# A change to a kernel

A Trainium2 kernel in raw Bass. Each change is traced through the code before it is run; then its result is given, and at the end why.

## The inputs

From the reference program:

~~~python
D_MODEL = 1024
BATCH = 1
SEQ = 256
DEPTH = 2
CTX_LEN = 256
GRID_W = 64
MLA_HEADS = 8
QK_NOPE_DIM = 64
QK_ROPE_DIM = 32
QK_HEAD_DIM = QK_NOPE_DIM + QK_ROPE_DIM
V_HEAD_DIM = 64
Q_LORA_RANK = 256
KV_LORA_RANK = 128
MLA_OUT = MLA_HEADS * V_HEAD_DIM
CONV_DIM = 512
CONV_K = 3
IN_SPLITS = [Q_LORA_RANK,
             Q_LORA_RANK + KV_LORA_RANK,
             Q_LORA_RANK + KV_LORA_RANK + QK_ROPE_DIM,
             Q_LORA_RANK + KV_LORA_RANK + QK_ROPE_DIM + CONV_DIM,
             Q_LORA_RANK + KV_LORA_RANK + QK_ROPE_DIM + 2 * CONV_DIM]
D_IN = Q_LORA_RANK + KV_LORA_RANK + QK_ROPE_DIM + 3 * CONV_DIM
KV_COL_START = Q_LORA_RANK
KV_COL_END = Q_LORA_RANK + KV_LORA_RANK + QK_ROPE_DIM
MIX_WIDTH = MLA_OUT + CONV_DIM
D_FF = 2816
N_MOD = 9
ROPE_BASE = 10000.0
EPS = 1e-6
Q_BLOCK = 128
ATTN_SCALE = 1.0 / math.sqrt(QK_HEAD_DIM)
HEAD_DIM = 64
ROPE_THETA = 10000.0
NEG_INF = -1e30
NA_HEADS = 8
NA_WIN_H = 8
NA_WIN_W = 16
DIFF_HEADS = 4
SWA_BLOCK = 128
def setup_inputs(seed=0):
    out = dict(first_inputs(seed))
    for name, value in second_inputs(seed + 1).items():
        if name != "x":
            out[name + "_2"] = value
    return out
def setup_inputs(seed=0):
    import zlib
    import numpy as np
    out = dict(_drawn_inputs(seed))
    spreads = {}
    factors = {'ctx': 3.274,
     'b_ada': 2.979,
     'q_norm_w': 8.0,
     'kv_norm_w': 8.0,
     'norm1_g_2': 5.319,
     'norm2_g_2': 4.097,
     'na_rpb_2': 8.0,
     'diff_lambda_2': 4.436,
     'diff_subln_g_2': 4.998,
     'swa_sink_2': 8.0}
    for name, (base, spread) in spreads.items():
        noise = np.random.default_rng([zlib.crc32(name.encode()), seed]).standard_normal(out[name].shape)
        drawn = base * np.exp(spread * noise) if base else spread * noise
        out[name] = __import__('jax').numpy.asarray(drawn.astype(out[name].dtype))
    for name, factor in factors.items():
        out[name] = (out[name] * factor).astype(out[name].dtype)
    return out
~~~

## The kernel

This version passes the check below. Parts that the changes do not touch are left out, as marked.

~~~python
from contextlib import ExitStack
from functools import lru_cache
import concourse.bass as bass
import numpy as np
from concourse import mybir
F32 = mybir.dt.float32
F32R = mybir.dt.float32r
U32 = mybir.dt.uint32
BF16 = mybir.dt.bfloat16
ALU = mybir.AluOpType
ACT = mybir.ActivationFunctionType
AX = mybir.AxisListType.X
P = 128
D = 1024
KC = D // P
TL, TC = 256, 256
T = TL + TC
LAT, CTX = slice(0, TL), slice(TL, T)
# ... lines 19 to 22 left out
HEADS = 8
QK, NOPE, ROPE, VD = 96, 64, 32, 64
QRANK, KVRANK = 256, 128
CONV = 512
CC = CONV // P
# ... lines 28 to 36 left out
GRID = 64
NA_H, NA_W = 8, 16
HD = 64
DIFF_H = 4
# ... lines 41 to 50 left out
UNIT = 2048
BANKS = 8
PAIRS = NKEYS // 2
SUB = 8
BLOCK = 16
GROUP = 8
UP_BANKS = (0, 1, 6)
KEY_BANK, TURN_BANK = 2, 7
# ... lines 59 to 61 left out
def param_layout():
    sizes = dict(
        bias=NA_H * 6 * GRID, q_norm=2 * 2, kv_norm=2, conv_w=2 * 3 * CC, final1=KC, norm1=2 * KC, norm2=2 * KC, final2=KC,
        lam=4 * HD, subln=1, sink=SWA_Q,
        cos1=TL, sin1=TL, cos2=TL, sin2=TL, near=GRID, band=2 * P, iota=P, starts=TOPK,
        ident=P, norm_w=2 * 3 * KC, b_ada=2 * MOD1 * KC, b_mod=2 * MOD2 * KC, cond1=KC * 2)
    at, out = 0, {}
# ... lines 69 to 72 left out
def streams():
# ... lines 74 to 76 left out
    peer = lambda l: [(f"peer_q_{l}", 8, UNIT), (f"peer_keys_{l}", 1, UNIT), (f"up_{l}", PAIRS, UNIT), (f"down_{l}", PAIRS, UNIT)]
# ... lines 78 to 80 left out
ORDER = {0: (3, 2, 0, 1), 1: (0, 1)}
# ... lines 82 to 88 left out
def routing_units(l):
    tile, between, blocks = (16, 2, DENSE[0] // BLOCK) if l == 0 else (28, 4, DENSE[1] // BLOCK)
    first = tile * len(ORDER[l])
# ... lines 92 to 97 left out
def routing_panels(l):
    tiles, gates, rest = routing_units(l)
    keys, picks, up, p = [0], {}, {}, 4
# ... lines 101 to 145 left out
    before = [k for k in range(q) if row_buffer(k) == row_buffer(q)]
# ... lines 147 to 149 left out
    before = row_before(q)[0]
# ... lines 151 to 167 left out
    before = 0 if l == 0 else NKEYS - len(split_beside(0))
# ... lines 169 to 176 left out
class Plan:
    def __init__(self):
# ... lines 179 to 203 left out
        for l, name in ((0, "even"), (1, "odd")):
# ... lines 205 to 213 left out
            keys, picks, up, behind = routing_panels(l)
            tiles = routing_units(l)[0]
            for j in range(len(tiles)):
                self.key_unit[l, j] = self.use(name, f"peer_keys_{l}", 0, UNIT, 16 + keys[j] + 3)
                first = 0 if j == 0 else tiles[j - 1][keys_at(l, j - 1)] // 2
# ... lines 219 to 248 left out
class Steps:
    def __init__(self, eng, sem):
        self.eng, self.sem, self.n = eng, sem, 0
    def count(self, ins):
        ins.then_inc(self.sem, 1)
        self.n += 1
    def wait(self):
        self.eng.wait_ge(self.sem, self.n)
    def link(self, ins):
        self.count(ins)
        self.wait()
def first_places():
    at, out = 0, []
    for first, last, width in PAIR_BLOCKS:
# ... lines 263 to 265 left out
def wait_for(eng, sem, value):
    if value > 0:
        eng.wait_ge(sem, value)
# ... lines 269 to 271 left out
def build(nc, d, out_dram, stop=None):
    plan = Plan()
    lay, n_params = param_layout()
    with ExitStack() as ctx:
        sb = lambda name, shape: ctx.enter_context(nc.sbuf_tensor(name, shape, F32))
        sem = lambda name: ctx.enter_context(nc.semaphore(name))
# ... lines 278 to 280 left out
        def high_low(name, shape, at, floats=0):
# ... lines 282 to 285 left out
        work, work_at = placed("work", [P, WORK])
# ... lines 287 to 300 left out
        ps = [ctx.enter_context(nc.psum_tensor(f"bank{b}", [P, 512], F32)) for b in range(BANKS)]
        gates_dram = nc.dram_tensor("gates", [T // BLOCK, P, NKEYS * BLOCK], F32, kind="Internal").ap()
# ... lines 303 to 322 left out
        ident, iota = param("ident"), param("iota")
        turn_iota = ps[TURN_BANK][:, 3 * P:]
        neg_lam, lam_tmp, sub_gain = small[:, 0:1], small[:, 1:8], small[:, 8:9]
# ... lines 326 to 328 left out
        row_max, neg_max, row_sum, row_inv, sink_exp = (small[:, 16 + 8 * i:24 + 8 * i] for i in range(5))
# ... lines 330 to 334 left out
        panel_done = sem("panel_done")
# ... lines 336 to 346 left out
        x_added, summed, inverse_ready, table_ready = sem("x_added"), sem("summed"), sem("inverse_ready"), sem("table_ready")
        normed = sem("normed")
# ... lines 349 to 358 left out
        silu_ready, pair_free = sem("silu_ready"), sem("pair_free")
        bank_free, keys_copied = sem("bank_free"), sem("keys_copied")
        context_copied, values_copied = sem("context_copied"), sem("values_copied")
# ... lines 362 to 367 stand in the diff
        sub_squared, sub_rooted, sub_scaled = sem("sub_squared"), sem("sub_rooted"), sem("sub_scaled")
        keys_scored, keys_read, picks_ready = sem("keys_scored"), sem("keys_read"), sem("picks_ready")
        softmax_in, softmax_out, routed_copied = sem("softmax_in"), sem("softmax_out"), sem("routed_copied")
# ... lines 371 to 401 left out
        for i, (kind, name, s) in enumerate(stages):
            if kind in ("norm", "final"):
                before = stages[i - 1][0]
                s["order"] = (2, 3, 4, 5, 7, 6, 0, 1) if name == "odd_norm" else tuple(range(KC))
                s["sum_bank"], s["scale_bank"] = (7, 4) if name == "final2" else (2, 5) if before == "peer" else (5, 4) if before == "final" else (7, 6)
                s["before"], s["joined"] = before, before in ("ffn", "mix", "even", "odd")
                s["pooled"] = name == "odd_norm"
                s["sums"] = 2 if s["joined"] else 3 if s["pooled"] else KC
                if kind == "norm":
# ... lines 411 to 417 stand in the diff
        h_high = high_low("h_high", [P, KC, T], work_at, high_at)
        in_high = high_low("in_high", [P, 2, UNIT], work_at, high_at + KC * T)
# ... lines 420 to 434 left out
        probs, turned = take(4, T), take(4, 4, P)
# ... lines 436 to 439 left out
        mla_q, mla_k = take(HEADS, T), take(HEADS, T)
        mix_h_high = high_low("mix_h_high", [P, KC, T], work_at, shared_at)
        mix_w_high = high_low("mix_w_high", [P, 2, UNIT], work_at, shared_at + KC * T)
        mla_v = take(4, CONV)
# ... lines 444 to 461 left out
        na_q, na_k, na_v = take(4, T), take(4, T), take(4, CONV)
        df_q, df_k, df_v = take(4, T), take(4, T), take(4, CONV)
# ... lines 464 to 468 left out
        sub_rows = take(2 * DIFF_H, 2, P)
# ... lines 470 to 472 left out
        sw_q, sw_k, sw_v = take(8, TL), take(2, T), take(4, 256)
# ... lines 474 to 489 left out
        def proj_panel(name):
            return plan.panel0[name] + dict(mix_0=32, mix_1=32, even=24, odd=14)[name]
# ... lines 492 to 594 left out
        def weight_unit(name, s, k):
            if name[:3] == "ffn":
                return plan.in_unit[name][k]
            first = dict(mix="in_{}", even="even_in", odd="odd_in", peer="peer_q_{}")[name.split("_")[0]]
            return plan.unit0[first.format(s.get("l"))] + k
        def squares_of(name, s, k):
# ... lines 601 to 605 left out
            if not s["joined"]:
                t = s.get("t", TL)
                return work[:, k % (2 * T // t) * t:k % (2 * T // t) * t + t]
# ... lines 609 to 616 stand in the diff
            jobs, dsts = [], []
# ... lines 618 to 624 stand in the diff
            jobs, dsts, subs = [], [], []
            regions = ((0, slice(0, T), range(4)), (TL, CTX, range(2, 4)))
            for n0, keys, kbs in regions:
                for hd in range(DIFF_H):
# ... lines 629 to 641 stand in the diff
            jobs = []
            for hd in SWA_ORDER:
# ... lines 644 to 650 stand in the diff
                return rope_a, rope_b
            v = (df_v if name == "even" else sw_v).rearrange("p a b -> p (a b)")[:, 0:4 * TL]
            v = v.rearrange("p (a b c) -> p a b c", a=2, b=2)
# ... lines 654 to 656 left out
        def step_at(i):
            return 2 * (i // 4) + i % 2, i % 4 // 2
        def back_slot(p):
# ... lines 660 to 675 stand in the diff
        job_lists = {}
        for kind, name, s in stages:
            if kind == "mix":
                job_lists[name] = mla_jobs(s["t"])
            elif kind == "even":
                job_lists[name] = even_jobs()
            elif kind == "odd":
                job_lists[name] = odd_jobs()
        at = {}
        for i, (kind, name, s) in enumerate(stages):
# ... lines 686 to 715 left out
            if kind == "peer":
                nt = s["t"] // P
                counts["peer"] += 1
                counts["ptile"] += nt
                counts["rtile"] += DENSE[s["l"]] // P
                counts["free"] += 16
            if name in job_lists:
# ... lines 723 to 730 stand in the diff
            first = lay["ident"][0]
            sp.dma_start(params[:, first:], d["params"][:, first:]).then_inc(params_loaded, 16)
            sp.dma_start(x[:, :, LAT], d["x"]).then_inc(x_loaded, 16)
            sp.dma_start(x[:, :, CTX], d["ctx"]).then_inc(x_loaded, 16)
# ... lines 735 to 743 left out
            def peer_loads(name, l, t):
                nt, b0, t0, p0 = t // P, at[name]["peer"], at[name]["ptile"], plan.panel0[name]
# ... lines 746 to 755 left out
                def load_gelu(m):
                    sp.wait_ge(gelu_stored[m % 2], 16 * (b0 * PAIRS // 2 + m // 2 + 1))
                    dst = gelu_nears[l] if m % 4 < 2 else gelu_far
                    sp.dma_start(dst[:, m % 2, :, 0:t], gelu_dram[m, :, :, 0:t]).then_inc(gelu_loaded[m % 4], 16)
                def load_gates(g, half):
                    part = slice(half * blocks // 2, (half + 1) * blocks // 2)
                    src = gates_dram[part, :, g * GROUP * BLOCK:(g + 1) * GROUP * BLOCK].rearrange("b s k -> s b k")
                    sp.dma_start(gates_in(l, g)[:, part].rearrange("p b f k -> p b (f k)"), src).then_inc(gates_loaded[g % 2], 16)
# ... lines 764 to 836 left out
        def barrier(eng, me, k, wait=True):
# ... lines 838 to 842 left out
        def _(pe):
            mm = nc.tensor.matmul
# ... lines 845 to 852 left out
            def first_products(name, s, blocks):
                r0, n0 = at[name]["rounds"], at[name]["normed"] - KC
# ... lines 855 to 1023 left out
            def attention(name, beside_first_scores=lambda: None):
                jobs, dsts, subs = job_lists[name]
                n, m0, ns = 2 * len(jobs), at[name]["tile"], len(subs)
                def scores(i):
                    m, (k, q) = m0 + i, step_at(i)
                    j = jobs[k]
                    wait_for(pe, exp_done, m - 3)
# ... lines 1031 to 1048 stand in the diff
                    pe.wait_ge(turned_copied, turns_before(name, i) + 1)
# ... lines 1050 to 1056 stand in the diff
                            v = jobs[step_at(i - 1 + k)[0]]["v"][kb]
                            o = mm(ps[6 + p % 2][HD * k:HD * k + HD, t * P:t * P + P], v, turned[:, (m0 + i - 1 + k) % 4, kb, :],
                                   start=kb == 0, stop=kb == nb - 1)
                    o.then_inc(outs_done, 1)
                def turn_inverses(p):
                    pe.wait_ge(inverses_ready, 2 * (at[name]["out"] + p - ns) + 2)
                    for t in range(2):
                        inv = row_inv[:, inverses_of(name, p, t)]
                        for k in range(2):
                            o = mm(ps[6 + p % 2][HD * k:HD * k + HD, TL + t * P:TL + t * P + P], inv[:, k:k + 1].to_broadcast([P, HD]),
                                   ident, start=True, stop=True)
                    o.then_inc(inverses_turned, 1)
                def turn_sub(q):
# ... lines 1070 to 1072 left out
                    for t in range(2):
                        o = nc.tensor.transpose(ps[4 + r % 2][:, t * P:t * P + P], sub_rows[:, q, t, :], ident)
                    o.then_inc(probs_turned, 1)
                for i in range(4):
# ... lines 1077 to 1089 stand in the diff
                        if i == back_slot(p):
                            turn_inverses(p)
                            if ns:
                                turn_sub(p - ns)
            def projections(name, u0, specs, f0, p):
                seen = -1
                for u, j0, n, src, cols in specs:
                    pe.wait_ge(bank_free, f0 + p - BANKS + 1)
# ... lines 1098 to 1140 left out
            def mix_stage(name, s):
# ... lines 1142 to 1153 left out
                for c in range(HEADS // 2):
                    pe.wait_ge(bank_free, f0 + p - BANKS + 1)
# ... lines 1156 to 1192 left out
            def peer_stage(name, s):
                l, t, f0 = s["l"], s["t"], at[name]["free"]
                t0, r0 = at[name]["ptile"], at[name]["rtile"]
# ... lines 1196 to 1226 left out
                def gate_half(q):
                    b = q // 2
                    pe.wait_ge(marks_weighted, 2 * g0 + q + 1)
                    for c in range(2):
                        bank = KEY_BANK + 2 * (q % 2) + c
# ... lines 1232 to 1343 left out
        def _(act):
# ... lines 1345 to 1375 left out
            def norm_stage(name, s):
# ... lines 1377 to 1383 left out
                if "next" in s:
# ... lines 1385 to 1388 left out
                    for kc in range(KC):
                        act.wait_ge(scaled_ready, at[name]["scaled"] + kc + 1)
                        for half in range(t // TL):
                            c = slice(half * TL, half * TL + TL)
                            i = A(h[:, kc, c], h[:, kc, c], ACT.Identity, bias=s["shift"][:, kc, half:half + 1],
                                  scale=s["gain"][:, kc, half:half + 1])
# ... lines 1395 to 1398 left out
            def ffn_stage(name, s):
                t, f0, p0 = s["t"], at[name]["ffn"] * FC, plan.panel0[name]
                o0, q0 = at[name]["ffn"] * KC, p0 + 2 * FC
                def round_out(v):
# ... lines 1403 to 1409 left out
                    A(out_part(v), ring[:, u % SLOTS, 0:FH * P], ACT.Copy).then_inc(out_rounded, 1)
                def round_chunk(f):
# ... lines 1412 to 1417 left out
                    A(ffn_high(f)[:, 0:t], ffn_hidden[:, f, 0:t], ACT.Copy).then_inc(ffn_rounded, 1)
# ... lines 1419 to 1442 left out
                for v in range(2, 2 * KC):
                    round_out(v)
                    if v == 3:
                        if name == "ffn2_1":
                            act.wait_ge(lam_sums, 1)
                            A(lam_tmp[:, 2:4], lam_tmp[:, 0:2], ACT.Exp).then_inc(lam_exps, 1)
# ... lines 1449 to 1452 left out
            def round_part(name, kc):
                w = T if name in ("mix_0", "even") else TL
                A(parts_high[name][:, kc, 0:w], h[:, kc, 0:w], ACT.Copy).then_inc(parts_rounded, 1)
            def round_proj(name, dc):
                u = proj_unit(name, dc)
                act.wait_ge(slot_full[u % SLOTS], 16 * (u // SLOTS + 1))
                if dc >= proj_buffers(name):
                    act.wait_ge(panel_done, proj_panel(name) + dc - proj_buffers(name) + 1)
                A(proj_weights(name, dc), ring[:, u % SLOTS, dc % 2 * D:dc % 2 * D + D], ACT.Copy).then_inc(proj_rounded, 1)
            def out_stage(name):
                nb = proj_buffers(name)
# ... lines 1464 to 1466 left out
                for k in range(KC):
                    if k + nb < KC:
                        round_proj(name, k + nb)
                    square_behind(name, k)
            def attention(name):
                jobs, dsts, subs = job_lists[name]
                n, m0, ns = 2 * len(jobs), at[name]["tile"], len(subs)
                def exp(i):
                    m, job = m0 + i, step_at(i)[0]
# ... lines 1476 to 1486 stand in the diff
                    if i >= 4:
                        act.wait_ge(outs_done, outs_before(name, i - 4) + 1)
                    act.wait_ge(probs_turned, r + 1)
                    A(turned[:, m % 4, 0:nb, :], ps[4 + r % 2][:, 0:nb * P].rearrange("p (a b) -> p a b", b=P), ACT.Copy)\
                        .then_inc(turned_copied, 1)
                def copy_inverses(p):
                    act.wait_ge(inverses_turned, at[name]["out"] + p - ns + 1)
                    if p - ns >= 2:
                        act.wait_ge(pairs_scaled, at[name]["out"] + p - ns - 1)
                    A(rows_of(name)[:, p % 2].rearrange("p a b -> p (a b)"), ps[6 + p % 2][:, TL:2 * TL], ACT.Copy).then_inc(inverses_copied, 1)
                def copy_sub(q):
                    r = turns_before_sub(name, q)
# ... lines 1499 to 1505 stand in the diff
                        .then_inc(sub_squared, 1)
                pairs, before = parts_of(name)
                exp(0)
                exp(1)
                for i in range(n + 5):
# ... lines 1511 to 1523 stand in the diff
                        act.wait_ge(sub_squared, 2 * ns)
                        A(sub_root, sub_root, ACT.Sqrt, bias=eps[:, 0:1], scale=1.0 / P).then_inc(sub_rooted, 1)
# ... lines 1526 to 1531 left out
                    for p in range(ns, n // 4):
                        if i == back_slot(p) + 3:
                            for kc in pairs.get(p - ns, ()):
                                if ns:
                                    act.wait_ge(turned_copied, turns_before_sub(name, p - ns) + 1)
                                act.wait_ge(pairs_scaled, at[name]["out"] + p - ns + 1)
                                round_part(name, kc)
            def root(name, k, dst, panel, bank, cols, width):
                act.wait_ge(panel_done, plan.panel0[name] + panel + 1)
                A(dst, ps[bank][:, 0:cols], ACT.Sqrt, bias=eps[:, 0:1], scale=1.0 / width).then_inc(root_ready, 1)
            def mix_stage(name, s):
# ... lines 1543 to 1545 left out
                for c, (src, cols, p) in enumerate(((mla_cq[:, 0], t, 0), (mla_cq[:, 1], t, 1), (mla_ckv, T, 2))):
                    act.wait_ge(bank_free, f0 + p + 1)
                    A(mla_sq[:, c, 0:cols], src[:, 0:cols], ACT.Square).then_inc(squares_ready, 1)
                round_unit(name, s, 5)
                root(name, 0, mla_rq[:, 0:t], 8, 8 % BANKS, t, QRANK)
                root(name, 1, mla_rkv[:, :], 9, 9 % BANKS, T, KVRANK)
                for k in range(6, 8):
                    round_unit(name, s, k)
                if t == T:
# ... lines 1555 to 1561 stand in the diff
                    act.wait_ge(panel_done, plan.panel0[name] + p + 1)
                    i = A(mla_k[0:NOPE, hd, :], ps[p % BANKS][half, :], ACT.Copy)
                    if hd % 2:
                        i.then_inc(keys_copied, 1)
                for tt in range(4):
                    act.wait_ge(panel_done, plan.panel0[name] + 28 + tt + 1)
                    A(mla_v[:, tt, :], ps[(28 + tt) % BANKS][:, :], ACT.Copy).then_inc(values_copied, 1)
# ... lines 1569 to 1575 left out
            def peer_stage(name, s):
# ... lines 1577 to 1579 left out
                keys, picked, up, behind = routing_panels(l)
                tiles, gates, rest = routing_units(l)
                gelu_out, gate_tile, down_high = gelu_parts[l], gate_tiles[l], down_highs[l]
                def round_up(n):
# ... lines 1584 to 1587 left out
                    A(up_high[:, n % 3, :], ring[:, u % SLOTS, n % 2 * D:n % 2 * D + D], ACT.Copy).then_inc(up_rounded, 1)
# ... lines 1589 to 1594 left out
                def copy_keys(tt):
                    for b in range(4):
                        act.wait_ge(panel_done, p0 + 16 + keys[tt] + b + 1)
                        A(sc[:, 4 * b:4 * b + 4, :].rearrange("p a b -> p (a b)"), ps[KEY_BANK + b][:, :], ACT.Copy).then_inc(keys_scored, 1)
                def copy_gates(q):
# ... lines 1600 to 1602 left out
                    for c in range(2 * (q % 2), 2 * (q % 2) + 2):
                        act.wait_ge(gates_done, 4 * (g0 + b) + c + 1)
                        A(gate_tile[:, b % 2, :, 4 * c:4 * c + 4], ps[KEY_BANK + c][:, :].rearrange("p (t k) -> p k t", k=P),
                          ACT.Copy).then_inc(gates_copied, 1)
# ... lines 1607 to 1705 left out
        def _(dve):
            V = nc.vector
            steps = Steps(dve, dve_step)
            link = steps.link
# ... lines 1710 to 1801 left out
            def norm_stage(name, s):
                t, tiles = s.get("t", TL), s.get("t", TL) // P
                r = ps[s["scale_bank"]][:, 0:t]
                first = s["before"] == "mods"
# ... lines 1806 to 1824 left out
                else:
                    dst = x if name == "final1" else h
# ... lines 1827 to 1897 left out
            def split_part(name, kc):
                w = T if name in ("mix_0", "even") else TL
                dve.wait_ge(parts_rounded, at[name]["parts"] + parts_order(name).index(kc) + 1)
                V.tensor_tensor(h_low[:, kc, 0:w], h[:, kc, 0:w], parts_high[name][:, kc, 0:w].bitcast(F32), ALU.subtract)\
                    .then_inc(parts_split, 1)
            def split_proj(name, dc):
                slot, w = proj_unit(name, dc) % SLOTS, slice(dc % 2 * D, dc % 2 * D + D)
                dve.wait_ge(proj_rounded, at[name]["parts"] + dc + 1)
                V.tensor_tensor(ring_low[:, slot, w], ring[:, slot, w], proj_weights(name, dc).bitcast(F32), ALU.subtract)\
                    .then_inc(proj_split, 1)
            def add_outs(name, gate, t):
                for dc in range(KC):
                    join_squares(name, dc - 1)
                    dve.wait_ge(panel_done, proj_panel(name) + dc + 1)
# ... lines 1912 to 1914 left out
            def attention(name, beside_first_scores=lambda: None):
                jobs, dsts, subs = job_lists[name]
                n, m0, ns = 2 * len(jobs), at[name]["tile"], len(subs)
# ... lines 1918 to 1924 stand in the diff
                        if kind == "na":
                            add = param("bias", h=NA_H, i=6, c=GRID)[:, hd, 2 - 2 * t:6 - 2 * t, :].rearrange("p i c -> p (i c)")
# ... lines 1927 to 1951 stand in the diff
                    if name == "odd":
                        link(V.tensor_tensor(row_sum[:, at_k], row_sum[:, at_k], sink_exp[:, at_k], ALU.add))
                    V.reciprocal(row_inv[:, at_k], row_sum[:, at_k]).then_inc(inverses_ready, 1)
                def scale_pair(p):
                    dve.wait_ge(outs_done, outs_before(name, 4 * p + 2) + 1)
                    dve.wait_ge(inverses_copied, at[name]["out"] + p - ns + 1)
                    V.tensor_tensor(dsts[p - ns], ps[6 + p % 2][:, LAT], rows_of(name)[:, p % 2].rearrange("p a b -> p (a b)"), ALU.mult)\
                        .then_inc(pairs_scaled, 1)
                def scale_sub(q):
                    for t in range(2):
                        o = V.tensor_scalar(sub_rows[:, q, t, :], sub_rows[:, q, t, :], sub_root[:, q, t:t + 1], None, ALU.mult)
# ... lines 1963 to 1965 left out
                    maximum(i)
                beside_first_scores()
# ... lines 1968 to 1976 stand in the diff
                    if ns and i == 4 * ns + 4:
                        dve.wait_ge(sub_rooted, 1)
                        link(V.reciprocal(sub_root, sub_root))
                    if i % 4 == 0 and ns <= i // 4 - 1 < 2 * ns:
                        scale_sub(i // 4 - 1 - ns)
# ... lines 1982 to 1994 left out
            def rope(name, p, rows, quarter, cos, sin, scale=1.0):
                k = p % 2
                a, b = rope_of(name)
                src = ps[p % BANKS][rows, LAT]
                steps.wait()
                V.stream_shuffle(b[rows, k], src, swapped(quarter)).then_inc(dve_step, 1)
                steps.n += 1
                steps.count(V.scalar_tensor_tensor(a[rows, k], src, scale, cos[rows, :], ALU.mult, ALU.mult))
                steps.wait()
                link(V.scalar_tensor_tensor(b[rows, k], b[rows, k], scale, sin[rows, :], ALU.mult, ALU.mult))
                return a[:, k], b[:, k]
            def arrived(name, p):
                dve.wait_ge(panel_done, plan.panel0[name] + p + 1)
            def mix_stage(name, s):
                l, t, r0 = s["l"], s["t"], at[name]["root"]
                pe_rows = slice(NOPE, QK)
                cos, sin = param("cos1"), param("sin1")
                for p, (dst, cols) in enumerate(((mla_cq[:, 0], t), (mla_cq[:, 1], t), (mla_ckv, T))):
                    arrived(name, p)
                    V.tensor_copy(dst[:, 0:cols], ps[p][:, 0:cols]).then_inc(bank_free, 1)
# ... lines 2015 to 2019 left out
                V.tensor_tensor(mla_kpe[pe_rows, LAT], a[pe_rows], b[pe_rows], ALU.add).then_inc(bank_free, 1)
# ... lines 2021 to 2028 left out
                V.reciprocal(mla_rq[:, 0:t], mla_rq[:, 0:t]).then_inc(bank_free, 1)
                dve.wait_ge(root_ready, r0 + 2)
                V.reciprocal(mla_rkv, mla_rkv).then_inc(bank_free, 1)
# ... lines 2032 to 2037 left out
                for c in range(CC):
                    arrived(name, 10 + 2 * c)
                    V.tensor_copy(mla_gc[:, 0:t], ps[(10 + 2 * c) % BANKS][:, 0:t]).then_inc(bank_free, 1)
                    arrived(name, 11 + 2 * c)
                    dve.wait_ge(bank_free, at[name]["free"] + 11 + 2 * c)
                    V.tensor_tensor(mla_u[:, c, 0:t], mla_gc[:, 0:t], ps[(11 + 2 * c) % BANKS][:, 0:t], ALU.mult).then_inc(bank_free, 1)
# ... lines 2044 to 2046 left out
                steps.wait()
                steps.count(V.tensor_copy(mla_k[pe_rows, :, :], spread(mla_kpe[pe_rows, :], 1, HEADS)))
                for c in range(2):
                    p = 18 + c
# ... lines 2051 to 2057 stand in the diff
                    i.then_inc(bank_free, 1)
# ... lines 2059 to 2065 stand in the diff
                attention(name)
                add_outs(name, s["gate"], t)
            def rotated_chunks(name, s, p, dst, chunks, ctx_too, scale=1.0):
                last = 9 if name == "even" else 5
# ... lines 2070 to 2076 stand in the diff
                    if p % 2 == 0 and unit_behind(p) is not None and unit_behind(p) <= last:
                        split_unit(name, s, unit_behind(p))
                return p
            def copied_panels(name, p, dsts, s=None, shift=0):
                for k, dst in enumerate(dsts):
                    arrived(name, p)
                    src = ps[(p + shift) % BANKS][:, 0:int(np.prod(dst.shape[1:]))]
                    if len(dst.shape) == 3:
                        src = src.rearrange("p (a b) -> p a b", a=dst.shape[1])
                    V.tensor_copy(dst, src).then_inc(bank_free, 1)
# ... lines 2087 to 2090 left out
            def even_stage(name, s):
                attention_params()
                for c in range(4):
                    arrived(name, c)
                    V.tensor_scalar(na_q[:, c, :], ps[c][:, :], HD ** -0.5, None, ALU.mult).then_inc(bank_free, 1)
# ... lines 2096 to 2102 stand in the diff
                split_unit(name, s, 11)
                p = copied_panels(name, p, [df_v[:, c, :] for c in range(2)])
                steps.wait()
                attention(name, lambda: copied_panels(name, p, [df_v[:, c, :] for c in range(2, 4)]))
                add_outs(name, s["gate"], T)
            def odd_stage(name, s):
# ... lines 2109 to 2112 left out
                steps.wait()
                attention(name, lambda: copied_panels(name, p, [sw_v[:, c, :] for c in range(2, 4)], shift=2))
                add_outs(name, s["gate"], TL)
            def peer_stage(name, s):
# ... lines 2117 to 2125 left out
                b0, e0, r0 = at[name]["peer"], at[name]["peer"] * NKEYS, at[name]["rtile"]
# ... lines 2127 to 2154 left out
                for j, tt in enumerate(ORDER[l]):
# ... lines 2156 to 2163 left out
                    def top16(vals, idx, src, spare):
# ... lines 2165 to 2168 left out
                        steps.wait()
# ... lines 2170 to 2227 left out
                def marks(q):
# ... lines 2229 to 2232 left out
                    first = first_mark[:, q % 2]
# ... lines 2234 to 2324 left out
        def _(pool):
            G = nc.gpsimd
            steps = Steps(pool, pool_step)
# ... lines 2328 to 2398 left out
def rope_tables(quarter, rows_of):
    t = np.arange(TL)
    inv = np.float32(10000.0) ** (-np.arange(0, 2 * quarter, 2, dtype=np.float32) / np.float32(2 * quarter))
    ar = (t // GRID).astype(np.float32)[None, :] * inv[:, None]
    ac = (t % GRID).astype(np.float32)[None, :] * inv[:, None]
    cos = np.concatenate([np.cos(ar), np.cos(ar), np.cos(ac), np.cos(ac)])
    sin = np.concatenate([-np.sin(ar), np.sin(ar), -np.sin(ac), np.sin(ac)])
# ... lines 2406 to 2460 left out
    na = NA_H * HD
# ... lines 2462 to 2508 left out
    for name, (at, size) in lay.items():
# ... lines 2510 to 2523 left out
~~~

## The check

Each version is built for the chip and then run in the instruction-level simulator with its race detector on. The run must end, and the outputs must be finite and agree with the reference within bounds. A version can fail by a data race, a semaphore race, a deadlock, NaN or inf, wrong values, a read of memory that it has not written, or a refusal by the build. The simulator fills memory that was never written with NaN and refuses most reads of bytes that still belong to an earlier tile. The race detector takes semaphore waits and drains, with what follows from them, as order. Queue order serves between TensorE's matmuls and transposes, except in the row-tile case below; on another engine it does not order a compute instruction's write after an earlier compute instruction's read, whatever the distance. It also counts as data races, when nothing orders them, two engines on one PSUM bank and 32-partition quadrant, reads included; two matmuls from different row tiles of one tiling mode into one bank and quadrant; and two Pool instructions in which different Q7 cores both read or both write the same 16 partitions, the cores being counted from each operand's start partition. A wait on an engine's compute instruction covers its earlier compute instructions. Most reads of SBUF or PSUM bytes last written under another tensor's name are refused, padding included.

## Change 1, to the kernel above

~~~diff
--- before.py
+++ after.py
@@ -362,6 +362,7 @@
         lora_ready, conv_input, conv_ready = sem("lora_ready"), sem("conv_input"), sem("conv_ready")
         scores_done, max_ready, exp_done = sem("scores_done"), sem("max_ready"), sem("exp_done")
         probs_turned, turned_copied = sem("probs_turned"), sem("turned_copied")
+        probs_joined = sem("probs_joined")
         outs_done, rows_ready = sem("outs_done"), sem("rows_ready")
         inverses_ready, pairs_scaled = sem("inverses_ready"), sem("pairs_scaled")
         inverses_turned, inverses_copied = sem("inverses_turned"), sem("inverses_copied")
@@ -411,7 +412,7 @@
                     s["next"] = stages[i + 1][1:]
                 norm_of[stages[i - 1][1]] = name, s
         counts = dict(norm=0, added=0, ffn=0, free=4, square=0, root=0, lora=0, conv=0, tile=0, out=0, mod=0,
-                      peer=0, ptile=0, rtile=0, parts=0, scaled=0, normed=0, rounds=0, keys=0, context=0, pv=0, summed=0, joined=0, sub=0)
+                      peer=0, ptile=0, rtile=0, parts=0, scaled=0, normed=0, rounds=0, keys=0, context=0, pv=0, summed=0, joined=0, turn=0)
         take = scratch()
         ffn_hidden, ffn_silu, mod_rows = take(FC, T), take(2, T), take(2, COLS)
         high_at = (FC + 2) * T + 2 * COLS
@@ -609,8 +610,8 @@
             if k in (0, KC - 1):
                 return h[:, KC - 1, :] if s["before"] == "ffn" else work[:, 0:T]
             return ps[4 + k % 2][:, :] if s["before"] == "ffn" else work[:, (1 + k % 2) * T:(2 + k % 2) * T]
-        def job(q, k, nk, v, scale, prep=None):
-            return dict(q=q, k=k, nk=nk, v=v, scale=scale, prep=prep)
+        def job(q, k, nk, v, prep=None):
+            return dict(q=q, k=k, nk=nk, v=v, prep=prep)
         def q_tiles(ap, n0):
             return [ap(slice(n0 + P * t, n0 + P * t + P)) for t in range(2)]
         def mla_jobs(t):
@@ -618,7 +619,7 @@
             for n0, keys, kbs in ((0, slice(0, T), range(4)), (TL, CTX, range(2, 4)))[:1 if t == TL else 2]:
                 for hd in range(HEADS):
                     jobs.append(job(q_tiles(lambda c, hd=hd: mla_q[0:QK, hd, c], n0), mla_k[0:QK, hd, keys],
-                                    128 * len(kbs), [mla_v[:, kb, VD * hd:VD * hd + VD] for kb in kbs], QK ** -0.5))
+                                    128 * len(kbs), [mla_v[:, kb, VD * hd:VD * hd + VD] for kb in kbs]))
                 dsts += [h[:, c, n0:n0 + TL] for c in range(HEADS // 2)]
             return jobs, dsts, []
         def even_jobs():
@@ -629,13 +630,13 @@
                     for m in range(2):
                         jobs.append(job(q_tiles(lambda c, hd=hd, m=m: head_half(df_q, m, hd, c), n0),
                                         head_half(df_k, m, hd, keys), 128 * len(kbs),
-                                        [df_v[:, kb, P * hd:P * hd + P] for kb in kbs], HD ** -0.5))
+                                        [df_v[:, kb, P * hd:P * hd + P] for kb in kbs]))
                     subs.append(h[:, 4 + hd, n0:n0 + TL])
             for n0, keys, kbs in regions:
                 for hd in range(NA_H):
                     jobs.append(job(q_tiles(lambda c, hd=hd: head_half(na_q, hd % 2, hd // 2, c), n0),
                                     head_half(na_k, hd % 2, hd // 2, keys), 128 * len(kbs),
-                                    [na_v[:, kb, HD * hd:HD * hd + HD] for kb in kbs], 1.0, ("na", hd) if n0 == 0 else None))
+                                    [na_v[:, kb, HD * hd:HD * hd + HD] for kb in kbs], ("na", hd) if n0 == 0 else None))
                 dsts += [h[:, c, n0:n0 + TL] for c in range(NA_H // 2)]
             return jobs, dsts, subs
         def odd_jobs():
@@ -644,7 +645,7 @@
                 n = hd // (SWA_Q // SWA_KV)
                 jobs.append(job(q_tiles(lambda c, hd=hd, n=n: head_half(sw_q, n % 2, (n // 2) * 4 + hd % 4, c), 0),
                                 head_half(sw_k, n % 2, n // 2, slice(0, T)), T,
-                                [sw_v[:, kb, HD * n:HD * n + HD] for kb in range(4)], 1.0, ("swa", hd)))
+                                [sw_v[:, kb, HD * n:HD * n + HD] for kb in range(4)], ("swa", hd)))
             return jobs, [h[:, c, LAT] for c in range(KC)], []
         def rope_of(name):
             if name.startswith("mix"):
@@ -660,16 +661,15 @@
             return 4 * p + 5
         def turns_before(name, i):
             ns = len(job_lists[name][2])
-            return at[name]["tile"] + at[name]["sub"] + i + sum(back_slot(ns + q) < i for q in range(ns))
+            steps_turned = i // 2 if i < 4 * ns else i - 2 * ns
+            return at[name]["turn"] + steps_turned + sum(back_slot(ns + q) < i for q in range(ns))
         def turns_before_sub(name, q):
             jobs, dsts, subs = job_lists[name]
-            return at[name]["tile"] + at[name]["sub"] + min(2 * len(jobs), back_slot(len(subs) + q) + 1) + q
+            return at[name]["turn"] + min(2 * len(jobs), back_slot(len(subs) + q) + 1) - 2 * len(subs) + q
         def conv_rounded_at(name, j):
             return 6 + j // 2 if name == "mix_1" else 19 + j
         def outs_before(name, i):
-            jobs, dsts, subs = job_lists[name]
-            ns = len(subs)
-            return at[name]["pv"] + (i if i < 4 * ns else 4 * ns + (i - 4 * ns) // 2)
+            return at[name]["pv"] + i // 2
         def inverses_of(name, p, t):
             k = (at[name]["tile"] + 4 * p + 2 * t) % 8
             return slice(k, k + 2)
@@ -723,8 +723,8 @@
                 counts["parts"] += KC
                 counts["tile"] += 2 * len(job_lists[name][0])
                 counts["out"] += len(job_lists[name][1])
-                counts["sub"] += len(job_lists[name][2])
-                counts["pv"] += 2 * len(job_lists[name][0]) - 2 * len(job_lists[name][1])
+                counts["turn"] += 2 * len(job_lists[name][0]) - len(job_lists[name][2])
+                counts["pv"] += len(job_lists[name][0])
         block = ctx.enter_context(nc.Block())
         @block.sync
         def _(sp):
@@ -1031,18 +1031,23 @@
                     mm(ps[m % 4][:, 0:j["nk"]], j["q"][q], j["k"], start=True, stop=True).then_inc(scores_done, 1)
                 def turn(i):
                     m, j, r = m0 + i, jobs[step_at(i)[0]], turns_before(name, i)
-                    pe.wait_ge(exp_done, m + 1)
+                    if i < 4 * ns:
+                        pe.wait_ge(probs_joined, i // 2 + 1)
+                        src = probs[:, (m - 1) % 4]
+                    else:
+                        pe.wait_ge(exp_done, m + 1)
+                        src = probs[:, m % 4]
                     wait_for(pe, turned_copied, r - 1)
                     for kb in range(j["nk"] // P):
-                        o = nc.tensor.transpose(ps[4 + r % 2][:, kb * P:kb * P + P], probs[:, m % 4, kb * P:kb * P + P], ident)
+                        o = nc.tensor.transpose(ps[4 + r % 2][:, kb * P:kb * P + P], src[:, kb * P:kb * P + P], ident)
                     o.then_inc(probs_turned, 1)
                 def sub_outs(i):
                     m, j = m0 + i, jobs[step_at(i)[0]]
                     pe.wait_ge(turned_copied, turns_before(name, i) + 1)
-                    wait_for(pe, rows_ready, i - 1)
+                    wait_for(pe, rows_ready, i // 2 - 1)
                     nb, dv = j["nk"] // P, j["v"][0].shape[1]
                     for kb in range(nb):
-                        o = mm(ps[6 + m % 2][:, 0:dv], turned[:, m % 4, kb, :], j["v"][kb], start=kb == 0, stop=kb == nb - 1)
+                        o = mm(ps[6 + i // 2 % 2][:, 0:dv], turned[:, m % 4, kb, :], j["v"][kb], start=kb == 0, stop=kb == nb - 1)
                     o.then_inc(outs_done, 1)
                 def outs(i):
                     p, t = i // 4, step_at(i)[1]
@@ -1050,7 +1055,7 @@
                     if t == 0 and p - ns >= 2:
                         pe.wait_ge(pairs_scaled, at[name]["out"] + p - ns - 1)
                     elif t == 0:
-                        wait_for(pe, rows_ready, 4 * ns)
+                        wait_for(pe, rows_ready, 2 * ns)
                     nb = jobs[step_at(i)[0]]["nk"] // P
                     for kb in range(nb):
                         for k in range(2):
@@ -1077,13 +1082,15 @@
                     scores(i)
                 beside_first_scores()
                 for i in range(n + 4):
-                    if i < n:
+                    if 4 * ns <= i < n:
                         turn(i)
                     if i % 2:
                         for k in range(i + 3, min(i + 5, n)):
                             scores(k)
-                    if 2 <= i < 4 * ns + 2:
+                    if i % 2 and 3 <= i < 4 * ns + 2:
                         sub_outs(i - 2)
+                    if i % 2 and i < 4 * ns:
+                        turn(i)
                     elif i % 2 and 4 * ns + 3 <= i < n + 2:
                         outs(i - 2)
                     for p in range(ns, n // 4):
@@ -1476,11 +1483,13 @@
                     j = jobs[job]
                     k, nk = m % 8, j["nk"]
                     act.wait_ge(max_ready, m + 1)
-                    if i >= 4:
+                    if i >= 4 and i - 4 < 4 * ns and i % 2:
+                        act.wait_ge(probs_joined, (i - 4) // 2 + 1)
+                    elif i >= 4:
                         act.wait_ge(probs_turned, turns_before(name, i - 4) + 1)
                     if name == "odd":
                         A(sink_exp[:, k:k + 1], param("sink")[:, SWA_ORDER[job]:SWA_ORDER[job] + 1], ACT.Exp, bias=neg_max[:, k:k + 1])
-                    A(probs[:, m % 4, 0:nk], ps[m % 4][:, 0:nk], ACT.Exp, bias=neg_max[:, k:k + 1], scale=j["scale"],
+                    A(probs[:, m % 4, 0:nk], ps[m % 4][:, 0:nk], ACT.Exp, bias=neg_max[:, k:k + 1],
                       accum_out=row_sum[:, k:k + 1]).then_inc(exp_done, 1)
                 def copy_turned(i):
                     m, r, nb = m0 + i, turns_before(name, i), jobs[step_at(i)[0]]["nk"] // P
@@ -1499,7 +1508,7 @@
                     act.wait_ge(probs_turned, r + 1)
                     A(subs[q], ps[4 + r % 2][:, 0:2 * P], ACT.Copy, scale=sub_gain).then_inc(turned_copied, 1)
                 def square_sub(i):
-                    act.wait_ge(rows_ready, i + 1)
+                    act.wait_ge(rows_ready, i // 2 + 1)
                     q = step_at(i)[1]
                     wait_for(act, sub_squared, 2 * (i // 4) + q)
                     A(sub_square, sub_rows[:, i // 4, q, :], ACT.Square, accum_out=sub_root[:, i // 4, q:q + 1])\
@@ -1511,13 +1520,15 @@
                     for q in range(ns):
                         if i == back_slot(ns + q) + 1:
                             copy_sub(q)
-                    if i < n:
+                    if 4 * ns <= i < n:
                         copy_turned(i)
                     for p in range(ns, n // 4):
                         if i == back_slot(p) + 1:
                             copy_inverses(p)
                     if i + 2 < n:
                         exp(i + 2)
+                    if i % 2 and i < 4 * ns:
+                        copy_turned(i)
                     if i >= 4 and i % 2 and (i - 4) // 4 < ns:
                         square_sub(i - 4)
                     if ns and i == 4 * ns + 4:
@@ -1555,7 +1566,7 @@
                     for c in range(2):
                         act.wait_ge(panel_done, plan.panel0[name] + 18 + c + 1)
                         for j in range(4):
-                            i = A(mla_q[NOPE:QK, 4 * c + j, CTX], ps[(18 + c) % BANKS][ROPE * j:ROPE * j + ROPE, CTX], ACT.Copy)
+                            i = A(mla_q[NOPE:QK, 4 * c + j, CTX], ps[(18 + c) % BANKS][ROPE * j:ROPE * j + ROPE, CTX], ACT.Copy, scale=QK ** -0.5)
                         i.then_inc(context_copied, 1)
                 for hd in range(HEADS):
                     p, half = 24 + hd // 2, slice(hd % 2 * NOPE, hd % 2 * NOPE + NOPE)
@@ -1918,7 +1929,7 @@
                 def maximum(i):
                     m, (job, t) = m0 + i, step_at(i)
                     j = jobs[job]
-                    k, bank, scale = m % 8, ps[m % 4], j["scale"]
+                    k, bank = m % 8, ps[m % 4]
                     dve.wait_ge(scores_done, m + 1)
                     if j["prep"]:
                         (kind, hd), cols = j["prep"], LAT
@@ -1927,25 +1938,25 @@
                         else:
                             add, cols = param("band", a=2, b=P)[:, t], slice((1 - t) * P, (2 - t) * P)
                         link(V.tensor_tensor(bank[:, cols], bank[:, cols], add, ALU.add))
-                    link(V.tensor_reduce(row_max[:, k:k + 1], bank[:, 0:j["nk"]], AX, ALU.max))
                     if name == "odd":
+                        link(V.tensor_reduce(row_max[:, k:k + 1], bank[:, 0:j["nk"]], AX, ALU.max))
                         V.tensor_scalar(neg_max[:, k:k + 1], row_max[:, k:k + 1], param("sink")[:, hd:hd + 1], -1.0, ALU.max, ALU.mult)\
                             .then_inc(max_ready, 1)
                     else:
-                        V.tensor_scalar(neg_max[:, k:k + 1], row_max[:, k:k + 1], -scale, None, ALU.mult).then_inc(max_ready, 1)
+                        V.tensor_reduce(neg_max[:, k:k + 1], bank[:, 0:j["nk"]], AX, ALU.max, negate=True).then_inc(max_ready, 1)
+                def join_probs(i):
+                    m, nk = m0 + i, jobs[step_at(i)[0]]["nk"]
+                    k, first, second = m % 8, probs[:, (m - 1) % 4, 0:nk], probs[:, m % 4, 0:nk]
+                    factor = row_inv[:, k:k + 1]
+                    dve.wait_ge(exp_done, m + 1)
+                    link(V.reciprocal(row_inv[:, k - 1:k + 1], row_sum[:, k - 1:k + 1]))
+                    link(V.scalar_tensor_tensor(factor, factor, neg_lam, row_sum[:, k - 1:k], ALU.mult, ALU.mult))
+                    V.scalar_tensor_tensor(first, second, factor, first, ALU.mult, ALU.add).then_inc(probs_joined, 1)
                 def normalise_sub(i):
-                    m, p, (job, t) = m0 + i, i // 4, step_at(i)
-                    k, src = m % 8, ps[6 + m % 2][:, 0:P]
+                    k, (job, t) = (m0 + i) % 8, step_at(i)
                     dve.wait_ge(outs_done, outs_before(name, i) + 1)
-                    link(V.reciprocal(row_inv[:, k:k + 1], row_sum[:, k:k + 1]))
-                    inv = row_inv[:, k:k + 1]
-                    dst = sub_rows[:, p, t, :]
-                    if i % 2:
-                        link(V.tensor_tensor(inv, inv, neg_lam, ALU.mult))
-                        dve.wait_ge(rows_ready, i)
-                        V.scalar_tensor_tensor(dst, src, inv, dst, ALU.mult, ALU.add).then_inc(rows_ready, 1)
-                    else:
-                        V.tensor_scalar(dst, src, inv, None, ALU.mult).then_inc(rows_ready, 1)
+                    V.tensor_scalar(sub_rows[:, i // 4, t, :], ps[6 + i // 2 % 2][:, 0:P], row_inv[:, k - 1:k], None, ALU.mult)\
+                        .then_inc(rows_ready, 1)
                 def inverses(i):
                     p, at_k = i // 4, inverses_of(name, i // 4, step_at(i)[1])
                     dve.wait_ge(exp_done, m0 + i + 1)
@@ -1968,9 +1979,11 @@
                 for i in range(n + 5):
                     if i % 2 and 4 * ns <= i < n:
                         inverses(i)
+                    if i % 2 and i < 4 * ns:
+                        join_probs(i)
                     if i + 3 < n:
                         maximum(i + 3)
-                    if 3 <= i < 4 * ns + 3:
+                    if i % 2 == 0 and 4 <= i < 4 * ns + 3:
                         normalise_sub(i - 3)
                     if i % 4 == 3 and 4 * ns + 7 <= i < n + 4:
                         scale_pair(i // 4 - 1)
@@ -2051,7 +2064,7 @@
                     arrived(name, p)
                     if t == T:
                         dve.wait_ge(context_copied, at[name]["context"] + c + 1)
-                    a, b = rope(name, p, slice(0, P), ROPE // 4, cos, sin)
+                    a, b = rope(name, p, slice(0, P), ROPE // 4, cos, sin, QK ** -0.5)
                     for j in range(4):
                         rows = slice(ROPE * j, ROPE * j + ROPE)
                         i = V.tensor_tensor(mla_q[pe_rows, 4 * c + j, LAT], a[rows], b[rows], ALU.add)
@@ -2059,7 +2072,7 @@
                 for hd in range(HEADS):
                     p, half = 20 + hd // 2, slice(hd % 2 * NOPE, hd % 2 * NOPE + NOPE)
                     arrived(name, p)
-                    i = V.tensor_copy(mla_q[0:NOPE, hd, 0:t], ps[p % BANKS][half, 0:t])
+                    i = V.tensor_scalar(mla_q[0:NOPE, hd, 0:t], ps[p % BANKS][half, 0:t], QK ** -0.5, None, ALU.mult)
                     if hd % 2:
                         i.then_inc(bank_free, 1)
                 steps.wait()
@@ -2070,7 +2083,7 @@
                 for c in range(chunks):
                     arrived(name, p)
                     if ctx_too:
-                        steps.count(V.tensor_copy(dst[:, c, CTX], ps[p % BANKS][:, CTX]))
+                        steps.count(V.tensor_scalar(dst[:, c, CTX], ps[p % BANKS][:, CTX], scale, None, ALU.mult))
                     a, b = rope(name, p, slice(0, P), HD // 4, param("cos2"), param("sin2"), scale)
                     V.tensor_tensor(dst[:, c, LAT], a, b, ALU.add).then_inc(bank_free, 1)
                     p += 1
@@ -2096,7 +2109,7 @@
                     if c % 2:
                         split_unit(name, s, unit_behind(c + 1))
                 p = copied_panels(name, 4, [na_k[:, c, :] for c in range(4)], s)
-                p = rotated_chunks(name, s, p, df_q, 4, True)
+                p = rotated_chunks(name, s, p, df_q, 4, True, HD ** -0.5)
                 p = rotated_chunks(name, s, p, df_k, 4, True)
                 split_unit(name, s, 10)
                 p = copied_panels(name, p, [na_v[:, c, :] for c in range(4)])
~~~

### Trace

1. The diff in order.
- New semaphore `probs_joined`.
- Counter `sub` becomes `turn`.
- `scale` leaves the job dicts of `mla_jobs`, `even_jobs` and `odd_jobs`.
- `turns_before`, `turns_before_sub`, `outs_before` and the `turn`/`pv` totals are renumbered.
- PE: `turn` reads the joined slot for differential steps. `sub_outs` uses banks 6 and 7 by pair. The `rows_ready` thresholds halve and the loop is reordered.
- ACT: `exp` waits on `probs_joined` or `probs_turned` and drops its scale. `square_sub` and the `copy_turned` placement change. The context copy of `mla_q` gains a scale.
- DVE: `maximum` reduces negated, `join_probs` is new, `normalise_sub` runs once per pair. The q scaling moves into rope, `tensor_scalar` and `rotated_chunks`.

2. Totals. In `even`, 4 heads × 2 regions give ns=8, with 16 differential and 16 na jobs, so n=64 and 4·ns=32. Turns are 16 (pairs) + 32 (na) + 8 (sub) = 56, and `2 * len(jobs) - len(subs)` = 64−8 = 56. Outs are 16 + 16 = 32 = `len(jobs)`. For `mix_0`, n=32 gives 32 turns and 16 outs, both matching. The bases stay even, so the first turn still takes bank 4.

3. Turn indices. Step 1 gives 0, step 3 gives 1, step 31 gives 15, and step 32 gives 32−16=16. `back_slot(8)`=37: step 37 is 21, the sub turn is min(64,38)−16+0=22, and step 38 is 22+1=23. The last sub turn is 64−16+7=55. No index is skipped or doubled. On ACT, `copy_sub(0)` runs at loop 38 before `copy_turned(38)`, the same order.

4. Outs indices. `i // 2` gives 0 for step 1, 15 for step 31 and 16 for step 33. `scale_pair(p)` waits for (4p+2)//2+1 = 2p+2, covering both tiles of the pair. The `elif` now hangs on `if i % 2 and i < 4 * ns`. At i=33 only `sub_outs(31)` runs, since `outs` starts at 35. With ns=0 both new ifs are false and `outs` starts at 3.

5. Algebra. The target is p1V/s1 − λp2V/s2. `factor` becomes (1/s2)(−λ)s1, `first` becomes p1+factor·p2, and `normalise_sub` multiplies by `row_inv[:, k - 1:k]`=1/s1, which gives the target. The bases are even and i is odd, so k−1 never wraps, and `(m - 1) % 4` is the even slot. `turn` reads that slot, while `turned` is filled and read at `m % 4` of the odd step on both sides. The reciprocal and the factor are each linked, so both same-engine reads after writes are waited for.

6. Scale. Every non-unit scale must reach q exactly once. MLA: the NOPE rows 0:t use `tensor_scalar`, latent rope rows pass `QK ** -0.5` into both products of `rope`, and context rope rows use ACT's `scale=QK ** -0.5`. The key keeps the default 1.0. `df_q` passes `HD ** -0.5`, covering LAT through rope and CTX through the new `tensor_scalar`; `df_k` uses 1.0. The na and swa jobs had 1.0 already. The odd calls are left out; `sw_q` has only TL columns, so the context branch cannot concern it. The reduction takes `negate=True`, giving −max. The Trainium skill does not describe that argument; the name fits a negated result, and a small doubt stays.

7. Does `exp` overwrite probabilities still in use? exp(5) writes slot 1, last read by join(1): it waits `probs_joined` ≥ 1. exp(4) writes slot 0, read by turn(1): it waits `probs_turned` base+1. At the boundary, exp(33) waits joined 15 and exp(35) waits joined 16. exp(34) waits turn index 15, and exp(36) waits for `turns_before(32)+1`. Each wait names the last reader.

8. PSUM 6 and 7. `sub_outs(5)` is pair 2 in bank 6 and waits `rows_ready` ≥ 1, so pair 0 has been read. `sub_outs(31)`, pair 15, waits 14, so pair 13 has been read. First `outs` wait 2·ns=16. The df_v panels 22 and 23 sit in banks 6 and 7 and are copied by DVE before its loop; `sub_outs(1)` follows turn(1), which waits on join(1), and a wait covers earlier DVE instructions. Banks 4 and 5: turn r waits `turned_copied` ≥ r−1, so r−2 has left its bank.

9. `row_inv` reuse on DVE, where queue order does not order a write after a read. join(9) rewrites slots 0 and 1, of which `normalise_sub(1)` reads slot 0. `normalise_sub(5)` at loop 8 waits for `sub_outs(5)`, which waited `rows_ready` ≥ 1, so that read is closed. The factor read in join(1) is closed by exp(9), which waits joined ≥ 3. Into na: inverses(37) rewrites slots 4 and 5, of which `normalise_sub(29)`, the 15th `rows_ready`, reads slot 4. Its `exp_done` comes from exp(37) at ACT loop 35, after `square_sub(29)` at loop 33 waited `rows_ready` ≥ 15. inverses(39) follows exp(39) at loop 37, after `square_sub(31)` at 35.

10. `row_sum`: exp(8) rewrites slot 0, read in join(1). It waits on turn(5), behind join(5). `neg_max`: maximum(i+8) waits on scores(i+8), which waited for exp(i+4). The removed link between reduce and multiply guarded only `row_max`; the bias add before it keeps its link, and `max_ready` now rides on the reduce.

11. Could the engines wait in a ring? Take i=5. PE issues scores 8 and 9, needing exp 4 and 5. These ran at ACT loops 2 and 3, needing maxima 4 and 5 (DVE loops 1 and 2), turn(1) and join(1). Next `sub_outs(3)` needs `copy_turned(3)`, ACT loop 3. Then turn(5) needs join(5); DVE reached it after maximum(7), whose scores PE issued at loop 3, and `normalise_sub(1)`, whose outs PE issued at loop 3. ACT loop 5 runs exp(7), needing join(3), then `copy_turned(5)`, needing turn(5) and `sub_outs(1)`, then `square_sub(1)`. All dependencies point backwards. First trip: turn(1) needs exp(1), issued before the ACT loop.

12. Boundary ring: `copy_turned(35)` waits outs 16, which is `sub_outs(31)` at PE loop 33. `copy_turned(36)` waits 17, which is `outs(33)` at PE loop 35, needing `rows_ready` 16 from DVE loop 34. ACT at 36 waits `sub_squared` 16, and square 31 was issued at 35. It drains.

13. Operands. `scalar_tensor_tensor` on SBUF with [P,1] scalars starts every operand at partition 0, and `first` as output equals its input exactly. `neg_lam` is read sooner than before, at DVE loop 1; its writer is left out, with `steps.wait()` standing before `attention`. ACT Copy with a float scale follows out = func(scale·in).

14. Weighing: counts, slots and banks agree through the boundary, and no ring appears. The riskiest new access is the in-place join of `probs`, closed by `pe.wait_ge(probs_joined, i // 2 + 1)` and the `exp` waits. What remains is unseen uses of the old counters and the meaning of `negate`. The forecast is a pass.

Verdict before the run: it passes the check (chance of passing: 87 in 100).

### Result

The version failed with a data race.

~~~text
RaceCondition: Single-core race (core 0)
WRITE(work) without proper synchronization with prior op READ(mixer_w_high_58) which is PE instruction #8688, but this WRITE is only synchronized with PE instructions through #8674.
Prior Instruction I-11765 :  PE Matmult out=[dt.float32@bank7_set:[[512, 128], [1, 512]]] in=[dt.float32r@mixer_w_high_58_set:[[4096, 128], [1, 512]], dt.float32r@even_h_high_67_set+384:[[4096, 128], [1, 128]]] start_tensor_calc=True stop_tensor_calc=False tile_size=(128, 128) tile_position=(0, 0) 
Current Instruction I-29307 : ACT Activation wait:S[max_ready]>=51 out=[dt.float32@work_set+1024:[[22016, 128], [1, 512]], dt.float32@small_set+34:[[64, 128], [1, 1]]] in=[dt.float32@bank2_set:[[512, 128], [1, 512]], dt.float32@small_set+26:[[64, 128], [1, 1]], 1, 0] func=ActivationFunctionType.Exp  update:S[exp_done]++1
~~~

## Trying a fix

The current instruction is `exp(2)` of `even`: 32 tiles of `mix_0` and 16 of `mix_1` (stage order likely) give m=50, hence `max_ready` 51, bank 2 and slot 2 at work+1024. The prior one, PE #8688, opens the fourth `df_v` panel, panel 23, in bank 7 and still reads `mixer_w_high`, likely laid over `probs`. PE issues it in `beside_first_scores()`, after the first scores. Before, ACT loop 0 ran `copy_turned(0)` ahead of `exp(2)`; its `probs_turned` wait lay behind the panels. The change's `if 4 * ns <= i < n:` removed it, and `copy_turned(1)` follows `exp(3)`. A repair must order `exp(2)` and `exp(3)` after panel 23. One `panel_done` wait behind `exp(1)` serves both; `proj_panel("even")` is `panel0` + 24. `mix` and `odd`, with ns=0, keep `copy_turned(0)`.

~~~diff
--- before.py
+++ after.py
@@ -1517,4 +1517,6 @@
                 exp(0)
                 exp(1)
+                if ns:
+                    act.wait_ge(panel_done, proj_panel(name))
                 for i in range(n + 5):
                     for q in range(ns):
~~~

The wait covers panels 0 to 23, so every projection read of the weights precedes `exp(2)` and `exp(3)`; `exp(4)` and `exp(5)` follow turn(1) and join(1). ACT formerly stopped at this same point for turn(0), which PE issued after those panels, so no ring should arise. No semaphore or count changes. The remaining risk is a hidden second race or a wrong value from the joined probabilities; the printed slots and thresholds agree. Chance of passing: 87 in 100.

The patched version passed the check.

The run confirms that the `panel_done` wait closes the race, and the check reports no second fault; the patched version was not run on a chip. The try was wrong that `exp(3)` also needed a repair. DVE issues `maximum(3)` in its loop, after `beside_first_scores()` has waited for panels 22 and 23, so the `max_ready` wait of `exp(3)` already reaches past panel 23. Only `exp(2)` lacked that order. It cures: 24 panels are exactly the projections of `even`, and the join stays. It holds back `exp(2)` until the last panels are done, as the old code did. The stage order was a guess at left-out lines. The place of `mixer_w_high` was marked likely for the same reason, but the report itself shows that it shares bytes with the written slot.

## Why change 1 failed

The rule is the checker's: a write needs a wait, or what follows from one, after every earlier read of the same bytes on another engine. For i < 4, `exp` waits only for `max_ready`. For `exp(2)` that chain reaches PE no further than the first scores, because `maximum(2)` comes before DVE's `beside_first_scores()`. Before the change, the `probs_turned` wait of the first turn, which stood ahead of `exp(2)`, covered the projections too. The Trainium skill's architecture overview calls unsynced concurrent access to the same memory a real hazard, so on a chip (not run) `exp(2)` could overwrite weights that PE still reads.

The trace in hindsight. Step 7 asked only whether `exp` overwrites live probabilities and considered no exponential before `exp(4)`. It never asked who might still be reading the bytes that `exp(2)` writes. Step 8 did notice that DVE copies df_v panels 22 and 23 just before its loop, but used them only for banks 6 and 7. Step 11 traced the first trip for a deadlock and never for order.

Step 1 recorded the changed "`copy_turned` placement", yet no step listed what the old placement had ordered. The guards in the hunk printed as `if i >= 4 ...`, so the bare first exponentials could be seen. The printed `high_low(..., work_at, ...)` views showed that rounded weights live in the same `work` memory as `probs`.

Steps 2, 3 and 4, with the totals and indices, hold; the claim in step 14 that the riskiest access was the in-place join does not.

To carry over. When a change delays or removes a wait in the first trips of a pipelined loop, list every write issued behind it on that engine, and check which earlier readers of shared scratch memory, such as a preceding projection phase, only that wait covered.
